# A change to a kernel

A Trainium2 kernel in raw Bass. Each change is traced through the code before it is run; then its result is given, and at the end why.

## The inputs

From the reference program:

~~~python
D_MODEL = 1024
BATCH = 1
SEQ = 1024
DEPTH = 1
DEC_BATCH = 8
DEC_SEQ = 1
PAST_LEN = 8192
PAGE_SIZE = 128
MIX_WIDTH = D_MODEL
LRU_WIDTH = (3 * MIX_WIDTH) // 8
LRU_HEADS = 6
LRU_HEAD_DIM = LRU_WIDTH // LRU_HEADS
CONV_WIDTH = 4
LRU_C = 8.0
MLSTM_WIDTH = (3 * MIX_WIDTH) // 8
MLSTM_HEADS = 4
MLSTM_HEAD_DIM = MLSTM_WIDTH // MLSTM_HEADS
MLSTM_CHUNK = 128
POOL_WIDTH = MIX_WIDTH - LRU_WIDTH - MLSTM_WIDTH
POOL_WINDOWS = (2, 4, 8, 16)
POOL_GROUPS = 4
POOL_GROUP_DIM = POOL_WIDTH // POOL_GROUPS
POOL_BUF = 15
D_FF = 4 * D_MODEL
EPS = 1e-6
IN_COLS = 2 * LRU_WIDTH + 4 * MLSTM_WIDTH + 2 * MLSTM_HEADS + POOL_WIDTH
kernel_name = "hybrid_rglru_mlstm_pool_decode_step"
~~~

The reference program's inputs, by name, type and shape:

~~~text
x_prompt: float32 [1, 1024, 1024]
x_sample: float32 [8, 1, 1024]
state_lru_h: float32 [1, 8, 384]
state_lru_conv: float32 [1, 8, 3, 384]
state_mlstm_C: float32 [1, 8, 4, 96, 96]
state_mlstm_n: float32 [1, 8, 4, 96]
state_mlstm_m: float32 [1, 8, 4]
state_pool: float32 [1, 8, 15, 256]
c_prompt: float32 [1, 1024]
c_sample: float32 [8, 1024]
norm1_g: float32 [1, 1024]
norm2_g: float32 [1, 1024]
w_ada: float32 [1, 1024, 6144]
b_ada: float32 [1, 6144]
w_in: float32 [1, 1024, 2568]
conv_w: float32 [1, 4, 384]
conv_b: float32 [1, 384]
lru_wa: float32 [1, 6, 64, 64]
lru_ba: float32 [1, 6, 64]
lru_wx: float32 [1, 6, 64, 64]
lru_bx: float32 [1, 6, 64]
lru_lam: float32 [1, 384]
mlstm_bi: float32 [1, 4]
mlstm_bf: float32 [1, 4]
mlstm_norm_g: float32 [1, 4, 96]
pool_w: float32 [1, 4, 64, 64]
pool_scale: float32 [1, 4, 64]
w_out: float32 [1, 1024, 1024]
w_ff1: float32 [1, 1024, 4096]
w_ff2: float32 [1, 4096, 1024]
final_g: float32 [1024]
~~~

## The kernel

This version passes the check below. Parts that the changes do not touch are left out, as marked.

~~~python
from contextlib import ExitStack
import numpy as np
import concourse.bass as bass
from concourse import mybir
ALU = mybir.AluOpType
ACT = mybir.ActivationFunctionType
AX_X = mybir.AxisListType.X
F32 = mybir.dt.float32
F32R = mybir.dt.float32r
P = 128
D = 1024
SEQ = 1024
DEC = 8
TOK = SEQ + DEC
CH = TOK // 3
NCH = 3
LAST = CH - DEC
KT = D // P
# ... lines 19 to 21 left out
HEADS, HD = 4, 96
# ... lines 23 to 28 left out
LC = 128
# ... lines 30 to 32 left out
FF_BLOCKS = 4
NADA = 6 * KT
# ... lines 35 to 38 left out
N_MIX = 2 * LRU_T + 3 * ML_T + POOL_T
N_KQO = LRU_T + 3 * ML_T
N_OUT = KT
N_FF = FF_BLOCKS * 2 * KT
OUT_USES = 2 * KT
N_UNITS = N_MIX + OUT_USES + N_FF
# ... lines 45 to 50 stand in the diff
R0 = NADA - N_EARLY_W
_COLS = {}
_at = 0
for _n, _w in (("g1", KT), ("g2", KT), ("gf", KT), ("b_ada", NADA), ("conv_w", LRU_T * CONV), ("conv_b", LRU_T),
# ... lines 55 to 91 left out
    for kt in range(KT):
# ... lines 93 to 96 left out
    for kt in range(KT):
        p.append(("N", 2, kt))
        if kt in (4, 7):
# ... lines 100 to 103 left out
    after = {6: [("G1",)], 7: [("G2",)], 9: [("G3",)], 10: [("LRUC", 0)], 11: [("G4",)],
             12: [("LRUG", 0)], 13: [("LRUA", 0)], 14: [("LRUM", 0)], 15: [("LRUC", 1)],
             17: [("LRUG", 1)], 18: [("LRUA", 1)], 19: [("LRUM", 1)], 20: [("LRUC", 2)],
             22: [("LRUG", 2)], 23: [("LRUA", 2)], 24: [("LRUM", 2)], 25: [("SMA",)],
             26: [("TS",), ("LD", 0)]}
    o = 3 * N_KQO - 3 * ML_T
    for i, at in enumerate((1, 3, 5, 8, 10, 13, 16, 19)):
# ... lines 111 to 113 left out
    for at, steps in ((0, [("SMK",)]), (2, [("SMB", 0)]), (3, [("SMB", 1)]), (7, [("SMB", 2)]), (8, [("SMB", 3)]),
                      (9, [("LDO", 0)]), (10, [("SMC",), ("Y", 0)]), (12, [("Y", 1), ("POOLV", 0)]),
                      (14, [("YS",)]), (15, [("Y", 2), ("POOLV", 1)]), (16, [("Y", 3)]), (17, [("POOL", 0), ("POOLD",)]), (18, [("POOL", 1), ("Y", 4)]),
                      (19, [("Y", 5)]), (21, [("Y", 6)]), (22, [("Y", 7)])):
# ... lines 118 to 131 left out
AUX = ["X0", "X1", "X2", "X3", "X4"]
def dense_use(u, c):
    return ((2 * c + u) % NCH, (2 * c + u) // NCH) if u < 2 else (c, u)
def bank_uses(plan):
    count = {b: 0 for b in AUX}
    use = {}
    def add(key, bank):
        use[key] = (bank, count[bank])
        count[bank] += 1
# ... lines 141 to 150 left out
        elif k in ("G1", "G2", "G3", "G4", "Y", "YS"):
# ... lines 152 to 167 left out
        elif k == "POOL":
            for c in range(NCH):
                add((*s, c), ("X1", "X2")[c % 2])
# ... lines 171 to 176 stand in the diff
        self.sem, self.base, self.off = sem, 0, 0
    @property
    def at(self):
        return self.base + self.off
    def enter(self, i, per):
        self.before, self.per = self.at, per
        self.base, self.off = self.before + i * per, 0
    def leave(self, times):
        assert self.off == self.per, (self.off, self.per)
        self.base, self.off = self.before + times * self.per, 0
# ... lines 187 to 202 left out
def build(nc, I, O):
    plan, raw_seq = plan_mix()
    use = bank_uses(plan)
# ... lines 206 to 210 left out
    P_FF = P_MIX + P_NORM
# ... lines 212 to 216 left out
    PER = NCH * RAW
    N_SQ = NCH * KT
    U_FF = N_MIX + OUT_USES
    SKEW = OUT_USES - N_OUT
    OUT_STEPS = [(m, 0, m) for m in range(KT)] + [(KT + m, c, m) for m in range(KT) for c in (1, 2)]
    OUT_LAST = {v: k for k, (v, _, _) in enumerate(OUT_STEPS)}
    U_LAST = U_FF + (FF_BLOCKS - 1) * 2 * KT
    U_MID, P_MID = U_FF + 2 * KT, P_FF + NCH * KT
    P_LAST = P_FF + (FF_BLOCKS - 1) * NCH * KT
    N_LD_S = 1 + 4 + 2 * (4 + 1) + 1
    with ExitStack() as ctx:
        SLOT = TOK * 4
# ... lines 229 to 233 left out
        def at(name, shape, off, dt=F32):
            return nc.alloc_sbuf_tensor_at(name, shape, dt, offset=off)
        def new(name, shape, dt=F32):
            return at(name, shape, region(int(np.prod(shape[1:])) * 4), dt)
        rH = top[0]
# ... lines 239 to 241 left out
        Y_hi = at("Y_hi", [P, KT, TOK], rY, F32R)
        Y_lo = at("Y_lo", [P, KT, TOK], rY + KT * SLOT, F32R)
        RAWW = new("RAWW", [P, RAW, KT * P])
        W_hi = new("W_hi", [P, 2, KT * P], F32R)
        W_lo = new("W_lo", [P, 2, KT * P], F32R)
        rX = region(KT * SLOT)
        X = at("X", [P, KT, TOK], rX)
        slot = [rY + k * SLOT for k in range(2 * KT)]
        X0T = at("X0T", [P, KT, TOK], rY)
        WV_hi = at("WV_hi", [P, KT, VCOLS], slot[8], F32R)
        XR = [at(f"XR{t}", [P, SEQ + CONV - 1], slot[3 + t]) for t in range(3)]
# ... lines 253 to 258 stand in the diff
        PB = [at(f"PB{j}", [P, TOK], slot[6 + j]) for j in range(2)]
        OUTN = at("OUTN", [P, KT, TOK], rY)
        WV_raw = at("WV_raw", [P, KT, VCOLS], rX)
# ... lines 262 to 279 left out
        rN = region(14 * LC * 4)
        SQ, SS = at("SQ", [P, 2, CH], rN), at("SS", [P, TOK], rN + 2 * CH * 4)
        GT = at("GT", [P, 2, CH], rN)
        CW = KT * (DEC + 1)
        MOD, CTX = new("MOD", [P, NADA, DEC + 1]), new("CTX", [P, CW + 32 - DEC - 1])
# ... lines 285 to 290 stand in the diff
        SG = inx("SG", [P, 3 * ML_T, DEC])
        BDL = at("BDL", [P, 2 * LRU_T, P], slot[0])
        BDP = new("BDP", [P, POOL_T, P])
        UB, UO, UM = new("UB", [P, POOL_T, DEC, PBUF + 1]), new("UO", [P, POOL_T, PBUF]), new("UM", [P, DEC])
        MASK, T8 = inx("MASK", [P, LC]), new("T8", [P, DEC])
# ... lines 296 to 313 left out
        DB = [ctx.enter_context(nc.psum_tensor(f"D{c}", [P, 512], F32)) for c in range(NCH)]
        XB = {n: ctx.enter_context(nc.psum_tensor(n, [P, 512], F32)) for n in AUX}
        def dram(name, shape):
            return nc.dram_tensor(name, shape, F32).ap()
# ... lines 318 to 321 left out
        def col(name, k=0, n=1, p0=0, p1=P):
            a = _COLS[name][0] + k
            return COLS[p0:p1, a:a + n]
# ... lines 325 to 328 left out
        def wide(ap, n):
            return ap.unsqueeze(2).to_broadcast([ap.shape[0], ap.shape[1], n])
        def over(ap, n):
            return ap.unsqueeze(1).to_broadcast([ap.shape[0], n, ap.shape[1]])
# ... lines 333 to 336 left out
        def sem(name):
            return ctx.enter_context(nc.semaphore(name))
        d_full = [sem(f"dense{c}_full") for c in range(NCH)]
        d_free = [sem(f"dense{c}_free") for c in range(NCH)]
        x_full = {b: sem(f"{b}_full") for b in AUX}
        x_free = {b: sem(f"{b}_free") for b in AUX}
        raw_in = [sem(f"raw{r}_in") for r in range(RAW)]
        w_hi_ready, w_lo_ready = sem("w_hi_ready"), sem("w_lo_ready")
        full_ready = sem("full_ready")
        hi_ready, lo_ready = sem("hi_ready"), sem("lo_ready")
# ... lines 347 to 353 stand in the diff
        pool_step = sem("pool_step")
        u_kept, u_small = sem("u_kept"), sem("u_small")
        u1_diff, ada_half = sem("u1_diff"), sem("ada_half")
# ... lines 357 to 374 left out
        ex_ready, ex_exp, cn_ready = sem("ex_ready"), sem("ex_exp"), sem("cn_ready")
        z_ready, z_root, hm_ready = sem("z_ready"), sem("z_root"), sem("hm_ready")
        sma_t, sma_e, sr_stored = sem("sma_t"), sem("sma_e"), sem("sr_stored")
# ... lines 378 to 383 stand in the diff
            return sum(v % 2 == b and kind in KQO for v, (kind, _) in enumerate(UNIT_KIND[:u]))
        def raw_wait(e, key):
            n = raw_at[key]
            e.wait_ge(raw_in[n % RAW], 16 * (n // RAW + 1))
# ... lines 388 to 392 left out
        def load_raw(e, n):
            key = raw_seq[n]
            if key[0] == "ADA":
                w = AH * P
                e.dma_start(RAWW[:, n % RAW, :].rearrange("p (e n) -> p e n", e=2),
                            I["WADA"][2 * key[1]:2 * key[1] + 2, :, key[2] * w:(key[2] + 1) * w].rearrange("e p n -> p e n")
                            ).then_inc(raw_in[n % RAW], 16)
            else:
                u = key[1]
                e.dma_start(RAWW[:, n % RAW, :], I["W"][in_unit(u)]).then_inc(raw_in[n % RAW], 16)
        def raw_used(e, n):
            key = raw_seq[n]
            if key[0] == "W":
                e.wait_ge(w_lo_ready, key[1] + 1)
            elif key[2]:
                wait_full(e, ("ADA", key[1]))
            else:
                e.wait_ge(ada_half, ADA_ORDER.index(key[1]) + 1)
        def mod_ready(e):
            b, n = use[("ADT", NPAIR - 1)]
            e.wait_ge(x_free[b], n + 1)
        def bank(key):
            return XB[use[key][0]]
        def wait_full(e, key):
            b, n = use[key]
            e.wait_ge(x_full[b], n + 1)
        def free(key):
            return x_free[use[key][0]]
        block = ctx.enter_context(nc.Block())
        @block.sync
        def _(sp):
# ... lines 424 to 426 left out
            def load_o(c):
                sp.dma_start(OT[:], o_d.rearrange("(j p) t -> p j t", p=P)[:, :, c * LC:(c + 1) * LC]).then_inc(ld_o, 16)
            sp.dma_start(CTX[:, 0:CW], I["c"].rearrange("p k b -> p (k b)")).then_inc(ld_c, 16)
            sp.dma_start(COLS[:], I["cols"]).then_inc(ld_cols, 16)
            sp.dma_start(IDN[:], I["ident"]).then_inc(ld_idn, 16)
# ... lines 432 to 446 left out
            for s in plan:
# ... lines 448 to 512 left out
                elif k == "SMK":
                    sp.wait_ge(ts_stored, 32)
                    sp.wait_ge(v8_stored, 16)
                    for src, wide_t, t in ((sk_d, K128, K32), (sq_d, Q128, Q32)):
                        for q in range(4):
                            sp.dma_start(wide_t[q::4, :], src.rearrange("b (h d) -> (b h) d", d=HD)).then_inc(ld_s, 16)
                        sp.dma_start(t[:], src.rearrange("b (h d) -> (b h) d", d=HD)).then_inc(ld_s, 16)
# ... lines 520 to 539 left out
            def load_residual(m):
                sp.dma_start(X[:, m, :], I["x"][m * P:(m + 1) * P, :]).then_inc(ld_xres[m], 16)
# ... lines 542 to 546 left out
            sp.wait_ge(x_free[b], n + 1)
# ... lines 548 to 552 left out
            sp.dma_start(O["m_p"], MP[:]).then_inc(out_done, 16)
            sp.wait_ge(h_ready, LRU_T)
            sp.dma_start(O["lru"], OUTL[:]).then_inc(out_done, 16)
            sp.dma_start(O["conv_p"], OUTC[:]).then_inc(out_done, 16)
            sp.dma_start(O["conv_s"], XS[:]).then_inc(out_done, 16)
            sp.wait_ge(u_small, POOL_T)
            sp.dma_start(O["pool_p"], UO[:]).then_inc(out_done, 16)
            sp.dma_start(O["pool_s"], UB[:]).then_inc(out_done, 16)
            for u in range(N_MIX + RAW, U_FF + RAW):
                r = (u + R0) % RAW
                sp.wait_ge(w_lo_ready, u - RAW + 1)
                sp.dma_start(RAWW[:, r, :], I["W"][N_MIX + (u - N_MIX) % KT if u < U_FF else u - SKEW]).then_inc(raw_in[r], 16)
            with sp.Fori(0, N_FF // RAW - 1) as g:
                for j in range(RAW):
                    r = (U_FF + R0 + j) % RAW
# ... lines 568 to 580 stand in the diff
            kind, kt, t0, n = where
            hi, lo = (Y_hi, Y_lo) if kind in ("Y", "Y3") else (H_hi, H_lo)
            if kind in ("Y3", "HS"):
                w = ML_T if kind == "Y3" else KT
                return hi[:, kt:kt + w, t0:t0 + n], lo[:, kt:kt + w, t0:t0 + n], \
# ... lines 586 to 613 left out
        def steps_of(paired=None):
# ... lines 615 to 618 left out
                else:
                    out += [(j, c, c, j) for j in (2 * p, 2 * p + 1) for c in range(NCH)]
            return out
# ... lines 622 to 639 stand in the diff
                nc.gpsimd.tensor_tensor(lo_v, fu_v, hi_v.bitcast(F32), ALU.subtract).then_inc(lo_ready, 1)
            steps = Rise(pool_step)
            def link(ins):
# ... lines 643 to 650 stand in the diff
            nc.gpsimd.memset(SS[:], 0.0).then_inc(ss_zero, 1)
            for s in plan:
                k = s[0]
                if k == "W":
# ... lines 655 to 670 left out
                elif s == ("POOLV", 0):
                    pool.wait_ge(h_ready, LRU_T)
                    for c in range(NCH):
                        pool.wait_ge(d_free[c], u_unit(0) + 1)
# ... lines 675 to 677 left out
                    for e, ((p0, p1), src) in enumerate(zip(HALVES, (PA[0], PB[0]))):
                        link(nc.gpsimd.tensor_scalar(src[p0:p1, 0:SEQ], src[p0:p1, 0:SEQ], col("inv_win", 0, 1, p0, p1), None, ALU.mult))
                        nc.gpsimd.tensor_tensor(U[p0:p1, 0:SEQ], src[p0:p1, 0:SEQ], U[p0:p1, 0:SEQ], ALU.subtract).then_inc(u_diff, 1)
# ... lines 681 to 687 stand in the diff
                        v = parts[q][0]
                        w_lo(g * RAW + (first + v), (first + v + R0) % RAW, (first + v) % 2)
                    if hidden is not None:
# ... lines 691 to 700 stand in the diff
                for kt in kts:
                    lo(*norm2_piece(c, kt))
            for k, (v, c, m) in enumerate(OUT_STEPS):
                u = N_MIX + v + 1
                if k == KT:
                    pool.wait_ge(w_lo_ready, u)
# ... lines 707 to 720 left out
            with pool.Fori(0, FF_BLOCKS - 2) as b:
                with pool.Fori(0, KT // RAW) as g:
                    units(U_MID, b * 4 + g, hidden=g, piece=b * (2 * PER) + g * PER + P_MID)
                with pool.Fori(0, KT // RAW) as g:
                    units(U_MID + KT, b * 4 + g)
            with pool.Fori(0, KT // RAW) as g:
# ... lines 727 to 732 stand in the diff
            def link(ins):
# ... lines 734 to 750 stand in the diff
            def hi_key(key):
                h, _, f = views(key)
                hi(full_at[key], h, f)
            def hi_norm(n, hi_v, lo_v, fu_v, shift, kt):
                if kt >= SHIFTED:
                    hi(n, hi_v, fu_v)
                else:
                    act.wait_ge(full_ready, n + 1)
                    nc.scalar.activation(hi_v, fu_v, ACT.Identity, bias=MOD[:, shift + kt, 0:1])
                    nc.scalar.activation(fu_v, fu_v, ACT.Identity, bias=MOD[:, shift + kt, 0:1]).then_inc(hi_ready, 1)
            def root(norm, c):
                wait_full(act, norm)
                nc.scalar.activation(SS[:, c * CH:(c + 1) * CH], bank(norm)[:, 0:CH], ACT.Sqrt, bias=EPT[:], scale=1.0 / D
                                     ).then_inc(root_ready, 1)
# ... lines 765 to 768 left out
            nc.scalar.activation(LS[:, 0, :], LS[:, 0, :], ACT.Exp, scale=-1.0).then_inc(la, 1)
# ... lines 770 to 772 left out
            for s in plan:
                k = s[0]
                if k == "SQ":
                    _, c, part = s
                    act.wait_ge(ld_x[c], 16)
                    for kt in range(part * KT // 2, (part + 1) * KT // 2):
# ... lines 779 to 781 left out
                        nc.scalar.activation(SQ[:, n % 2, :], X0T[:, kt, c * CH:(c + 1) * CH], ACT.Square).then_inc(sq_ready, 1)
                elif k == "WV":
                    act.wait_ge(ld_wv, 16)
                    k0 = 2 * s[1]
                    nc.scalar.activation(WV_hi[:, k0:k0 + 2, :], WV_raw[:, k0:k0 + 2, :], ACT.Copy).then_inc(wv_hi, 1)
# ... lines 787 to 795 left out
                elif k == "ADA" and s[2]:
# ... lines 797 to 800 left out
                    nc.scalar.activation(ADS[:], bank(key)[:, 0:2 * P], ACT.Copy).then_inc(free(key), 1)
# ... lines 802 to 805 left out
                elif k == "D":
# ... lines 807 to 811 left out
                    src = DB[d][:, 0:CH]
# ... lines 813 to 818 left out
                    elif kind in KQO:
                        n = ML_T * KQO.index(kind) + t
                        fn, scale = (ACT.Sigmoid, 1.0) if kind == "o" else (ACT.Copy, HD ** -0.5 if kind == "k" else 1.0)
# ... lines 822 to 836 left out
                elif k == "LRUG":
                    t = s[1]
                    for g, (dst, bias) in enumerate(((RG, "ba"), (IG, "bx"))):
                        for c in range(NCH):
                            key = (*s, g, c)
                            wait_full(act, key)
                            nc.scalar.activation(dst[:, c * CH:(c + 1) * CH], bank(key)[:, 0:CH], ACT.Sigmoid,
                                                 bias=col(bias, t)).then_inc(free(key), 1)
# ... lines 845 to 847 left out
                elif k == "LRUA":
                    t = s[1]
                    act.wait_ge(lv, 3)
                    nc.scalar.activation(TH[:], RG[:], ACT.Tanh, scale=LS[:, 5, t:t + 1]).then_inc(ah_ready, 1)
                    nc.scalar.activation(AG[:], RG[:], ACT.Exp, scale=LS[:, 4, t:t + 1]).then_inc(ah_ready, 1)
                elif k == "LRUM":
                    t = s[1]
                    act.wait_ge(m2_ready, t + 1)
                    nc.scalar.activation(MU[:], TH[:], ACT.Sqrt).then_inc(mult_ready, 1)
                elif k == "G1":
                    b, n = use[s]
                    act.wait_ge(x_free[b], n + 1)
                    link(nc.scalar.activation(GR[:, R_T, :], GR[:, R_F, :], ACT.Abs))
                    nc.scalar.activation(GR[:, R_T, :], GR[:, R_T, :], ACT.Exp, scale=-1.0).then_inc(ga, 1)
                    act.wait_ge(gv, 1)
                    nc.scalar.activation(GR[:, R_LN, :], GR[:, R_U, :], ACT.Ln).then_inc(ga, 1)
                elif k == "G3":
                    act.wait_ge(nm_ready, 1)
                    nc.scalar.activation(GR[:, R_INT, :], GR[:, R_M, :], ACT.Exp, bias=MPC[:], scale=-1.0).then_inc(int_ready, 1)
                    nc.scalar.activation(GR[:, R_W, :], GR[:, R_A, :], ACT.Exp, bias=GR[:, R_NM, LC - 1:LC]).then_inc(ga, 1)
                    act.wait_ge(gv, 4)
                    nc.scalar.activation(GR[:, R_EM, :], GR[:, R_EM, :], ACT.Exp, scale=-1.0).then_inc(ga, 1)
# ... lines 870 to 872 left out
                elif k == "AB":
                    act.wait_ge(z_ready, s[1] + 1)
                    nc.scalar.activation(SM4[:, 5, :], SM4[:, 4, :], ACT.Sqrt, bias=EPT[:], scale=1.0 / HD).then_inc(z_root, 1)
# ... lines 876 to 880 left out
                elif k == "SMA":
                    act.wait_ge(sma_t, 1)
                    nc.scalar.activation(SR[:, :, 0:2], SR[:, :, 0:2], ACT.Exp).then_inc(sma_e, 1)
                    nc.scalar.activation(SR[:, :, 2], SR[:, :, 3], ACT.Exp, scale=-1.0).then_inc(sma_e, 1)
                elif k == "SMC":
                    act.wait_ge(smc_z, 1)
                    nc.scalar.activation(D32[:, 5:6], D32[:, 4:5], ACT.Sqrt, bias=EPT[0:DEC * HEADS, :], scale=1.0 / HD).then_inc(smc_root, 1)
            def units(first, g, hidden=None, piece=None, square=None, paired=None, between=None):
                parts = next_parts(paired)
                for q, (j, c, bank, v) in enumerate(steps_of(paired)):
                    if q in parts:
                        w, last, use_of = parts[q]
                        w_hi(g * RAW + (first + w), (first + w + R0) % RAW, (first + w) % 2,
                             g * 16 + 16 * ((first + w + R0) // RAW + 1), last, g * RAW + (first - SKEW + use_of + 1))
                    n = g * RAW + (first - SKEW + v + 1)
                    if hidden is not None:
                        act.wait_ge(d_full[bank], n)
# ... lines 898 to 907 stand in the diff
            def out_done(v):
                k = OUT_LAST[v]
                return k % NCH, N_MIX + k // NCH + 1
# ... lines 911 to 917 left out
            for k, (v, c, m) in enumerate(OUT_STEPS):
                if c <= 1:
                    weights(N_MIX + v + 1)
                act.wait_ge(d_free[k % NCH], N_MIX + k // NCH + 1)
                if k >= 2:
                    act.wait_ge(ss_done, k - 1)
                nc.scalar.activation(SQ[:, k % 2, :], X[:, m, c * CH:(c + 1) * CH], ACT.Square).then_inc(sq_ready, 1)
# ... lines 925 to 928 left out
                    highs(0, OUT_NORM[k])
            root(("NORM", 2, 1), 1)
            weights(U_FF + 1)
# ... lines 932 to 940 stand in the diff
                units(U_FF + KT, g)
            with act.Fori(0, FF_BLOCKS - 2) as b:
                with act.Fori(0, KT // RAW) as g:
                    units(U_MID, b * 4 + g, hidden=g, piece=b * (2 * PER) + g * PER + P_MID)
                with act.Fori(0, KT // RAW) as g:
                    units(U_MID + KT, b * 4 + g)
# ... lines 947 to 953 stand in the diff
            V = nc.vector
            def link(ins):
                step.off += 1
                ins.then_inc(dve_step, 1)
                dve.wait_ge(dve_step, step.at)
            def tell(ins, s, n):
                ins.then_inc(s, 1)
                dve.wait_ge(s, n)
            def slot_free(n):
                if not (isinstance(n, int) and n < FUS):
                    dve.wait_ge(lo_ready, n - (FUS - 1))
# ... lines 965 to 975 left out
            V.tensor_reduce(SEL[:], IDN[:].rearrange("p (j i) -> p i j", j=P // 32)[:, 0:DEC + 1, :], AX_X, ALU.add).then_inc(sel_ready, 1)
# ... lines 977 to 1000 left out
            def inverse_root(norm, c):
                dve.wait_ge(root_ready, NORMS.index(norm) + 1)
                link(V.reciprocal(bank(norm)[:, 0:CH], SS[:, c * CH:(c + 1) * CH]))
# ... lines 1004 to 1030 left out
                        dve.sem_inc(free(("NS", s[1])), 1)
# ... lines 1032 to 1139 left out
                    put_free(V.tensor_tensor(KW[:], heads(bank(("KT", c))[:, 0:HEADS * HD]), wide(colh(1, c), HD), ALU.mult), ("KT", c))
# ... lines 1141 to 1260 left out
            def units(first, g, residual=None, hidden=None, piece=None, paired=None, between=None):
                for q, (j, c, bank, v) in enumerate(steps_of(paired)):
                    a, n = c * CH, g * RAW + (first - SKEW + v + 1)
                    if hidden is not None:
                        dve.wait_ge(d_free[bank], n)
                        slot_free(piece + q)
                        V.tensor_tensor(FU[:, FF_SLOT[q], 0:CH], GT[:, q % 2, :], GT[:, q % 2, :], ALU.mult).then_inc(full_ready, 1)
                        continue
                    gate, tiles = residual
                    add_residual(c, bank, n, tiles * RAW + j, tiles * RAW + (gate + j))
                    if between is not None and q >= 6:
                        between(q - 6)
            mod_ready(dve)
            def pieces2(c, kts):
                for kt in kts:
                    normed(X, ("NORM", 2, c), kt, P_MIX + c * KT + kt, 3 * KT, 4 * KT)
                if kt == norm_pieces(c)[-1]:
                    dve.wait_ge(full_ready, P_MIX + c * KT + kt + 1)
                    dve.sem_inc(free(("NORM", 2, c)), 1)
            for k, (v, c, m) in enumerate(OUT_STEPS):
                if k < KT:
                    u = N_MIX + v + 1
                    dve.wait_ge(w_lo_ready, u)
                    dve.wait_ge(w_hi_ready, u + 1)
                    V.tensor_tensor(W_lo[:, u % 2, :], RAWW[:, (u + R0) % RAW, :], W_hi[:, u % 2, :].bitcast(F32),
                                    ALU.subtract).then_inc(w_lo_ready, 1)
# ... lines 1287 to 1309 left out
            step.base, step.off = before + (FF_BLOCKS - 2) * 4 * RAW, 0
            with dve.Fori(0, KT // RAW) as g:
                units(U_LAST, g, hidden=g, piece=g * PER + P_LAST)
            units(U_LAST + KT, 0, residual=(5 * KT, 0))
# ... lines 1314 to 1329 stand in the diff
            def take(key):
                b, n = use[key]
                if n:
                    pe.wait_ge(x_free[b], n)
                return XB[b]
            def done(ins, key):
                ins.then_inc(x_full[use[key][0]], 1)
            def ada(i, half):
                raw = raw_wait(pe, ("ADA", i, half))
# ... lines 1339 to 1348 left out
            def ada_turn(key):
                bk, n = use[("ADA", key[1])]
                pe.wait_ge(x_free[bk], n + 1)
                ps = take(key)
                for e in range(2):
                    one = T.matmul(ps[:, 16 * e:16 * e + DEC + 1], ADS[:, e * P:(e + 1) * P], SEL[:], start=True, stop=True)
                done(one, key)
            def sum_squares(key, c, added, upto):
                pe.wait_ge(added, upto)
# ... lines 1358 to 1365 stand in the diff
                    one = T.matmul(DB[bank][:, 0:CH], w_l, hi[:, kt, a:b], start=False, stop=(kt == KT - 1))
                if k1 == KT:
                    one.then_inc(d_full[bank], 1)
# ... lines 1369 to 1371 left out
            for s in plan:
# ... lines 1373 to 1379 left out
                elif k == "V":
# ... lines 1381 to 1384 left out
                    pe.wait_ge(lo_ready, norm_done((a + m - 1) // CH))
# ... lines 1386 to 1392 left out
                elif k == "D":
                    _, u, c = s
                    if u >= 2:
                        pe.wait_ge(w_lo_ready, u + 1)
                        pe.wait_ge(lo_ready, norm_done(c))
                        pe.wait_ge(d_free[c], u)
                        dense(u % 2, c, H_hi, H_lo, c)
                elif k == "DK":
                    _, u, c, k0, k1 = s
                    d, n = dense_use(u, c)
                    pe.wait_ge(w_lo_ready, u + 1)
                    if n and k0 == 0:
                        pe.wait_ge(d_free[d], n)
                    for kt in range(k0, k1):
                        pe.wait_ge(lo_ready, full_at[("N", c, kt)] + 1)
                        dense(u % 2, c, H_hi, H_lo, d, kt, kt + 1)
                elif k == "G1":
                    b, n = use[("V", NLC)]
                    pe.wait_ge(x_free[b], n + 1)
# ... lines 1412 to 1456 left out
                elif k == "AB":
# ... lines 1458 to 1461 left out
                    else:
                        bk, n = use[("U", c - 1)]
                        pe.wait_ge(x_free[bk], n + 1)
# ... lines 1465 to 1469 left out
                    pe.wait_ge(x_free[bk], n + 1)
# ... lines 1471 to 1474 left out
                elif k == "U":
                    c = s[1]
                    bk, n = use[("KT", c)]
                    pe.wait_ge(x_free[bk], n + 1)
# ... lines 1479 to 1496 left out
                elif k == "POOL":
                    j = s[1]
                    u = N_MIX - LRU_T - POOL_T + j
                    pe.wait_ge((u_diff, u1_diff)[j], 2)
                    pe.wait_ge(u_small, j + 1)
# ... lines 1502 to 1508 stand in the diff
                        pe.wait_ge(w_lo_ready, g * 2 + (first + j + 1))
                    pe.wait_ge(lo_ready, ready(c))
                    pe.wait_ge(d_free[bank], g * 2 + (first - SKEW + v))
                    dense((first + j) % 2, c, hi, lo, bank)
# ... lines 1513 to 1522 stand in the diff
            def ff2(b, u, p, pairs):
                with pe.Fori(*pairs) as g:
                    units(u, b * KT + g, Y_hi, Y_lo, lambda c: b * (2 * PER) + (p + NCH * (KT - 1) + c + 1))
            for k, (v, c, m) in enumerate(OUT_STEPS):
                u = N_MIX + v
                if c <= 1:
                    pe.wait_ge(w_lo_ready, u + 1)
                pe.wait_ge(lo_ready, P_MIX)
                pe.wait_ge(d_free[k % NCH], N_MIX + k // NCH)
# ... lines 1532 to 1537 left out
            ff2(0, U_FF + KT, P_FF, (0, KT // 2))
            with pe.Fori(0, FF_BLOCKS - 2) as b:
                ff1(b, U_MID, (0, KT // 2))
# ... lines 1541 to 1547 stand in the diff
    a = {k: np.ascontiguousarray(v) for k, v in inputs.items()}
    f32 = np.float32
    def units(w):
        k, n = w.shape
        return w.reshape(k // P, P, n // P, P).transpose(2, 1, 0, 3).reshape(n // P, P, (k // P) * P)
# ... lines 1553 to 1562 left out
    W = np.concatenate([units(xr), units(k), units(q), units(o), units(u), units(gr), units(a["w_out"][0])] + mlp)
# ... lines 1564 to 1605 left out
    I = {n[3:]: nc.dram_tensor(n, v.shape, mybir.dt.from_np(v.dtype), kind="ExternalInput").ap() for n, v in arrays.items()}
# ... lines 1607 to 1622 left out
~~~

## The check

Each version is built for the chip and then run in the instruction-level simulator with its race detector on. The run must end, and the outputs must be finite and agree with the reference within bounds. A version can fail by a data race, a semaphore race, a deadlock, NaN or inf, wrong values, a read of memory that it has not written, or a refusal by the build. The simulator fills memory that was never written with NaN and refuses most reads of bytes that still belong to an earlier tile.

## Change 1, to the kernel above

~~~diff
--- before.py
+++ after.py
@@ -45,6 +45,10 @@
 RAW = 4
 FUS = 4
 NEG_BIG = -3.0e38
+SUM_AT = (0, LC, CH - LC)
+POOL_FIN = 2
+POOL_STORED = (4, 6)
+SUM_AFTER = (1, 3, 5)
 N_SP_RAW = 2 * len(ADA_START) + RAW
 SP_AFTER = {7: ("x1",), 9: ("w0",), 12: ("w1",), 15: ("wv", "x2", "w2")}
 N_EARLY_W = 3
@@ -171,6 +175,8 @@
     for n in (2, 3):
         for c in range(NCH):
             add(("NORM", n, c), ("X0", "X1", "X2")[c])
+    for c in range(NCH):
+        add(("SUM", c), "X4")
     return use
 class Rise:
     def __init__(self, sem):
@@ -253,6 +259,10 @@
         XC, RG = at("XC", [P, TOK], slot[6]), at("RG", [P, TOK], slot[7])
         IG, AG, TH = at("IG", [P, TOK], slot[11]), at("AG", [P, TOK], slot[12]), at("TH", [P, TOK], slot[13])
         BT, MU = at("BT", [P, TOK], slot[14]), at("MU", [P, TOK], slot[15])
+        WZ_hi, WZ_lo = (at(f"WZ_{n}", [P, KT * P], rH + k * SLOT, F32R) for k, n in enumerate(("hi", "lo")))
+        DG = [at(f"DG{c}", [P, 3, LC], rH + (2 + c) * SLOT) for c in range(NCH)]
+        XG = [at(f"XG{j}", [P, CH], rH + (5 + j) * SLOT) for j in range(POOL_FIN)]
+        INVS = at("INVS", [P, CH], rH + (5 + POOL_FIN) * SLOT)
         WR = [at(f"WR{u}", [P, KT * P], slot[12 + u]) for u in range(N_EARLY_W)]
         HS = [at(f"HS{t}", [P, TOK], slot[8 + t]) for t in range(3)]
         PA = [at(f"PA{j}", [P, TOK], slot[1 + j]) for j in range(2)]
@@ -285,6 +295,7 @@
         CTS = at("CTS", [P, CW], rH)
         ADS, SEL = new("ADS", [P, 2 * P]), new("SEL", [P, DEC + 1])
         COLS, IDN, ONE = new("COLS", [P, NCOLS]), new("IDN", [P, P]), new("ONE", [P, P])
+        RT = new("RT", [P, 2, NCH, 3])
         EPT, LS = new("EPT", [P, 1]), new("LS", [P, 6, LRU_T])
         XS, OUTC = new("XS", [P, LRU_T, DEC, CONV]), new("OUTC", [P, LRU_T, CONV - 1])
         OUTL = new("OUTL", [P, LRU_T, DEC + 1])
@@ -347,7 +358,7 @@
         sq_ready, ss_done = sem("sq_ready"), sem("ss_done")
         ss1_done = sem("ss1_done")
         root_ready = sem("root_ready")
-        NORMS = [("NS", c) for c in range(NCH)] + [("NORM", n, c) for n in (2, 3) for c in range(NCH)]
+        NORMS = [("NS", c) for c in range(NCH)] + [("NORM", 2, c) for c in range(NCH)]
         ss_zero = sem("ss_zero")
         act_step, dve_step = sem("act_step"), sem("dve_step")
         ld_x = [sem(f"ld_x{c}") for c in range(NCH)]
@@ -378,6 +389,9 @@
         ld_st, ld_s, ld_bdl = sem("ld_state"), sem("ld_s"), sem("ld_bdl")
         smb_h, h_stored, ld_h32 = sem("smb_h"), sem("h_stored"), sem("ld_h32")
         smc_z, smc_root, smc_y, y_stored, ld_y8 = (sem(n) for n in ("smc_z", "smc_root", "smc_y", "y_stored", "ld_y8"))
+        inv_done = sem("inv_done")
+        diag_ready, inv_kept, scaled = sem("diag_ready"), sem("inv_kept"), sem("scaled")
+        fin_pool = sem("fin_pool")
         fin_ready, out_done = sem("fin_ready"), sem("out_done")
         c_out, s_out = sem("c_out"), sem("s_out")
         def st_count(u, b):
@@ -568,13 +582,19 @@
                     sp.wait_ge(w_lo_ready, g * RAW + (U_FF + j + 1))
                     sp.dma_start(RAWW[:, r, :], I["W"][bass.ds(g * RAW + (U_FF - SKEW + RAW + j), 1)].rearrange("a p n -> p (a n)")
                                  ).then_inc(raw_in[r], 16)
-            sp.wait_ge(w_lo_ready, N_UNITS - RAW + 1)
-            sp.dma_start(RAWW[:, (N_UNITS + R0) % RAW, :], I["W"][N_UNITS - SKEW - 1]).then_inc(raw_in[(N_UNITS + R0) % RAW], 16)
             y_v = O["y"].rearrange("(k p) t -> p k t", p=P)
-            for c in range(NCH):
+            def store(kt, c):
+                sp.dma_start(y_v[:, kt, c * CH:(c + 1) * CH], OUTN[:, kt, c * CH:(c + 1) * CH]).then_inc(out_done, 16)
+            for c in range(NCH - 1):
                 for kt in range(KT):
                     sp.wait_ge(fin_ready, c * KT + kt + 1)
-                    sp.dma_start(y_v[:, kt, c * CH:(c + 1) * CH], OUTN[:, kt, c * CH:(c + 1) * CH]).then_inc(out_done, 16)
+                    store(kt, c)
+            for kt in range(POOL_FIN, KT):
+                sp.wait_ge(fin_ready, (NCH - 1) * KT + kt - POOL_FIN + 1)
+                store(kt, NCH - 1)
+                if kt in POOL_STORED:
+                    sp.wait_ge(fin_pool, POOL_STORED.index(kt) + 1)
+                    store(POOL_STORED.index(kt), NCH - 1)
             sp.wait_ge(s_out, 32)
             sp.wait_ge(out_done, 16 * (7 + NCH * KT))
         def piece_views(where, f):
@@ -622,18 +642,19 @@
         def next_parts(paired):
             out = {}
             for p in range(2):
-                if p or paired != 0:
+                if paired != p:
                     out[6 * p] = (2 * p + 1, NCH - 1, 2 * p - 1)
-                out[6 * p + 5 if p == paired else 6 * p + 3] = (2 * p + 2, 1 if p == paired else NCH - 1, 2 * p + (p == paired))
+                if p != 1 or paired != 1:
+                    out[6 * p + 5 if p == paired else 6 * p + 3] = (2 * p + 2, 1 if p == paired else NCH - 1, 2 * p + (p == paired))
             return out
-        WOVEN = ([], [], [], range(0, 3), range(3, 6), range(6, KT))
         OUT_NORM = {KT + 3 + i: range(i, i + 1) for i in range(KT)}
         FF_SLOT = [(P_FF + q) % FUS for q in range(PER)]
         @block.gpsimd
         def _(pool):
             def w_lo(u, raw, s, src=None):
                 pool.wait_ge(w_hi_ready, u + 1)
-                nc.gpsimd.tensor_tensor(W_lo[:, s, :], RAWW[:, raw, :] if src is None else src[:], W_hi[:, s, :].bitcast(F32),
+                hi_v, lo_v = (WZ_hi[:], WZ_lo[:]) if s is None else (W_hi[:, s, :], W_lo[:, s, :])
+                nc.gpsimd.tensor_tensor(lo_v, RAWW[:, raw, :] if src is None else src[:], hi_v.bitcast(F32),
                                         ALU.subtract).then_inc(w_lo_ready, 1)
             def lo(n, hi_v, lo_v, fu_v):
                 pool.wait_ge(hi_ready, n + 1)
@@ -643,8 +664,8 @@
                 steps.off += 1
                 ins.then_inc(pool_step, 1)
                 pool.wait_ge(pool_step, steps.at)
-            def add_square(n, c, s):
-                pool.wait_ge(sq_ready, n + (N_SQ + 1))
+            def add_square(n, c, s, square=None):
+                pool.wait_ge(sq_ready, (n if square is None else square) + (N_SQ + 1))
                 nc.gpsimd.tensor_tensor(SS[:, c * CH:(c + 1) * CH], SS[:, c * CH:(c + 1) * CH], SQ[:, s, :],
                                         ALU.add).then_inc(ss_done, 1)
                 pool.wait_ge(ss_done, n + 1)
@@ -681,7 +702,7 @@
                         pool.wait_ge(u_diff, e + 1)
             def clear():
                 nc.gpsimd.memset(SS[:], 0.0).then_inc(ss_zero, 1)
-            def units(first, g, hidden=None, piece=None, square=None, paired=None, between=None):
+            def units(first, g, hidden=None, piece=None, square=None, paired=None):
                 parts = next_parts(paired)
                 for q, (j, c, _, _) in enumerate(steps_of(paired)):
                     if q in parts:
@@ -691,10 +712,13 @@
                         f = hidden * RAW + j
                         lo(piece + q, tile(Y_hi, f, c * CH, (c + 1) * CH),
                            tile(Y_lo, f, c * CH, (c + 1) * CH), FU[:, FF_SLOT[q], 0:CH])
+                    if q == 5 and paired == 1:
+                        w_lo(N_UNITS - 1, (N_UNITS - 1 + R0) % RAW, None)
                     if square is not None:
-                        add_square(square + q, c, q % 2)
-                    if between is not None and q >= 6:
-                        between(q - 6)
+                        if paired != 1 or q < 6:
+                            add_square(square + q, c, q % 2)
+                        elif q % 2 == 0:
+                            add_square(square + 6 + c, c, 0, square + q)
             clear()
             pool.wait_ge(ss_zero, 2)
             def lows(c, kts):
@@ -727,6 +751,10 @@
                 units(U_LAST, g, hidden=g, piece=g * PER + P_LAST)
             units(U_LAST + KT, 0, square=N_SQ)
             units(U_LAST + KT, 1, square=N_SQ + PER, paired=1)
+            pool.wait_ge(scaled, POOL_FIN)
+            pool.wait_ge(inv_kept, 1)
+            for kt in range(POOL_FIN):
+                nc.gpsimd.tensor_tensor(OUTN[:, kt, (NCH - 1) * CH:], XG[kt][:], INVS[:], ALU.mult).then_inc(fin_pool, 1)
         @block.scalar
         def _(act):
             step = Rise(act_step)
@@ -734,17 +762,20 @@
                 step.off += 1
                 ins.then_inc(act_step, 1)
                 act.wait_ge(act_step, step.at)
-            def w_hi(u, raw, s, landed, bank=NCH - 1, uses=None):
+            def w_hi(u, raw, s, landed, bank=NCH - 1, uses=None, to=None):
                 if raw is None:
                     act.wait_ge(ld_w[u], 16)
                 else:
                     act.wait_ge(raw_in[raw], landed)
-                if uses is None and u >= 2:
+                if to is not None:
+                    pass
+                elif uses is None and u >= 2:
                     bank, n = dense_use(u - 2, NCH - 1)
                     act.wait_ge(d_full[bank], n + 1)
                 elif uses is not None:
                     act.wait_ge(d_full[bank], uses)
-                nc.scalar.activation(W_hi[:, s, :], WR[u][:] if raw is None else RAWW[:, raw, :], ACT.Copy).then_inc(w_hi_ready, 1)
+                nc.scalar.activation(W_hi[:, s, :] if to is None else to[:], WR[u][:] if raw is None else RAWW[:, raw, :],
+                                     ACT.Copy).then_inc(w_hi_ready, 1)
             def hi(n, hi_v, fu_v):
                 act.wait_ge(full_ready, n + 1)
                 nc.scalar.activation(hi_v, fu_v, ACT.Copy).then_inc(hi_ready, 1)
@@ -898,10 +929,17 @@
                         act.wait_ge(full_ready, piece + (q - 1))
                         nc.scalar.activation(GT[:, q % 2, :], DB[bank][:, 0:CH], ACT.Relu).then_inc(d_free[bank], 1)
                         hi(piece + q, tile(Y_hi, hidden * RAW + j, c * CH, (c + 1) * CH), FU[:, FF_SLOT[q], 0:CH])
+                    if q == 5 and paired == 1:
+                        u = N_UNITS - 1
+                        w_hi(u, (u + R0) % RAW, None, 16 * ((u + R0) // RAW + 1), to=WZ_hi)
                     if square is not None:
                         act.wait_ge(d_free[bank], n)
-                        if square + q >= 2:
+                        if paired != 1 or q < 8:
                             act.wait_ge(ss_done, square + (q - 1))
+                        elif q % 2 == 0:
+                            act.wait_ge(ss_done, square + 6 + c)
+                        else:
+                            wait_full(act, ("SUM", c - 1))
                         nc.scalar.activation(SQ[:, q % 2, :], tile(X, g * RAW + j, c * CH, (c + 1) * CH), ACT.Square).then_inc(sq_ready, 1)
                     if between is not None and q >= 6:
                         between(q - 6)
@@ -932,9 +970,15 @@
             highs(1, norm_pieces(1))
             root(("NORM", 2, 2), 2)
             highs(2, norm_pieces(2))
-            def roots(n, k):
-                for c in {2: (0,), 4: (1,), 5: (2,)}.get(k, ()):
-                    root(("NORM", n, c), c)
+            def last_roots(k):
+                if k in SUM_AFTER:
+                    c = SUM_AFTER.index(k)
+                    wait_full(act, ("SUM", c))
+                    nc.scalar.activation(RT[:, 0, c, :], bank(("SUM", c))[:, 0:3], ACT.Sqrt, bias=EPT[:], scale=1.0 / D
+                                         ).then_inc(free(("SUM", c)), 1)
+                if k == 3:
+                    for kt in range(POOL_FIN):
+                        nc.scalar.activation(XG[kt][:], X[:, kt, (NCH - 1) * CH:], ACT.Copy, scale=col("gf", kt)).then_inc(scaled, 1)
             for g in range(KT // RAW):
                 units(U_FF, g, hidden=g, piece=g * PER + P_FF, paired=0 if g == 0 else None)
             with act.Fori(0, KT // RAW) as g:
@@ -947,7 +991,9 @@
             with act.Fori(0, KT // RAW) as g:
                 units(U_LAST, g, hidden=g, piece=g * PER + P_LAST)
             units(U_LAST + KT, 0, square=N_SQ)
-            units(U_LAST + KT, 1, square=N_SQ + PER, paired=1, between=lambda k: roots(3, k))
+            units(U_LAST + KT, 1, square=N_SQ + PER, paired=1, between=last_roots)
+            wait_full(act, ("NORM", 3, NCH - 1))
+            nc.scalar.activation(INVS[:], bank(("NORM", 3, NCH - 1))[:, 0:CH], ACT.Copy).then_inc(inv_kept, 1)
         @block.vector
         def _(dve):
             step = Rise(dve_step)
@@ -1314,16 +1360,29 @@
             def final(c, kts):
                 for kt in kts:
                     a, b = c * CH, (c + 1) * CH
+                    wait_full(dve, ("NORM", 3, c))
                     V.scalar_tensor_tensor(out=OUTN[:, kt, a:b], in0=X[:, kt, a:b], scalar=col("gf", kt), in1=bank(("NORM", 3, c))[:, 0:CH],
                                            op0=ALU.mult, op1=ALU.mult).then_inc(fin_ready, 1)
+            def inverse_diagonal(c):
+                b, n = use[("SUM", c)]
+                dve.wait_ge(x_free[b], n + 1)
+                tell(V.reciprocal(RT[:, 1, c, :], RT[:, 0, c, :]), inv_done, c + 1)
+                V.tensor_tensor(DG[c][:], over(IDN[:], 3), wide(RT[:, 1, c, :], LC), ALU.mult).then_inc(diag_ready, 1)
             def after_last(k):
-                if k == 2:
-                    inverse_root(("NORM", 3, 0), 0)
-                final(0, WOVEN[k])
+                if k == 1:
+                    inverse_diagonal(0)
+                elif k == 2:
+                    final(0, range(6))
+                elif k == 3:
+                    final(0, range(6, KT))
+                    inverse_diagonal(1)
+                elif k == 4:
+                    final(1, range(6))
+                elif k == 5:
+                    final(1, range(6, KT))
             units(U_LAST + KT, 1, residual=(5 * KT, 1), paired=1, between=after_last)
-            for c in range(1, NCH):
-                inverse_root(("NORM", 3, c), c)
-                final(c, range(KT))
+            inverse_diagonal(NCH - 1)
+            final(NCH - 1, range(POOL_FIN, KT))
         @block.tensor
         def _(pe):
             T = nc.tensor
@@ -1358,8 +1417,9 @@
                 ps = take(key)
                 done(T.matmul(ps[:, 0:CH], ONE[:], SS[:, c * CH:(c + 1) * CH], start=True, stop=True), key)
             def dense(s, c, hi, lo, bank, k0=0, k1=KT):
+                w_his, w_los = (WZ_hi, WZ_lo) if s is None else (W_hi[:, s, :], W_lo[:, s, :])
                 for kt in range(k0, k1):
-                    w_h, w_l = W_hi[:, s, kt * P:(kt + 1) * P], W_lo[:, s, kt * P:(kt + 1) * P]
+                    w_h, w_l = w_his[:, kt * P:(kt + 1) * P], w_los[:, kt * P:(kt + 1) * P]
                     a, b = c * CH, (c + 1) * CH
                     T.matmul(DB[bank][:, 0:CH], w_h, hi[:, kt, a:b], start=(kt == 0), stop=False)
                     T.matmul(DB[bank][:, 0:CH], w_h, lo[:, kt, a:b], start=False, stop=False)
@@ -1502,7 +1562,7 @@
                     for c in range(NCH):
                         key = (*s, c)
                         done(T.matmul(take(key)[:, 0:CH], BDP[:, j, :], ST[u % 2][:, c * CH:(c + 1) * CH], start=True, stop=True), key)
-            def units(first, g, hi, lo, ready, paired=False, norm=None, norm_late=None):
+            def units(first, g, hi, lo, ready, paired=False, norm_late=None):
                 for k in range(2 * NCH):
                     j, c, bank, v = (k % 2, k // 2, k % 3, k // 3) if paired else (k // 3, k % 3, k % 3, k // 3)
                     if k == 0 or k == (1 if paired else NCH):
@@ -1513,10 +1573,6 @@
                     if norm_late is not None and k == 0:
                         key, late_c, upto = norm_late
                         sum_squares(key, late_c, ss_done, upto)
-                    if norm is not None and k in norm[2]:
-                        n, base, at = norm
-                        done_c = at.index(k)
-                        sum_squares(("NORM", n, done_c), done_c, ss_done, base + NCH * (KT - 2) + 2 * (done_c + 1))
             def ff1(b, u, pairs):
                 with pe.Fori(*pairs) as g:
                     units(u, b * KT + g, H_hi, H_lo, lambda c: P_MIX + norm_done(c))
@@ -1541,7 +1597,36 @@
                 ff2(b, U_MID + KT, P_MID, (0, KT // 2))
             ff1(0, U_LAST, (0, KT // 2))
             ff2(0, U_LAST + KT, P_LAST, (0, KT // 2 - 1))
-            units(U_LAST + KT, KT // 2 - 1, Y_hi, Y_lo, lambda c: P_LAST + NCH * (KT - 1) + c + 1, paired=True, norm=(3, N_SQ, (2, 4, 5)))
+            def column_sums(c):
+                pe.wait_ge(ss_done, N_SQ + NCH * (KT - 2) + c + 1)
+                pe.wait_ge(sq_ready, 2 * N_SQ + NCH * (KT - 2) + 2 * c + 2)
+                ps = take(("SUM", c))
+                for i, off in enumerate(SUM_AT):
+                    T.matmul(ps[:, i:i + 1], SS[:, c * CH + off:c * CH + off + LC], ONE[:, 0:1], start=True, stop=False)
+                    one = T.matmul(ps[:, i:i + 1], SQ[:, 1, off:off + LC], ONE[:, 0:1], start=False, stop=True)
+                done(one, ("SUM", c))
+            def spread(c):
+                pe.wait_ge(diag_ready, c + 1)
+                ps = take(("NORM", 3, c))
+                T.matmul(ps[:, 0:2 * LC], ONE[:], DG[c][:, 0:2, :].rearrange("p a n -> p (a n)"), start=True, stop=True)
+                done(T.matmul(ps[:, 2 * LC:CH], ONE[:], DG[c][:, 2, 3 * LC - CH:], start=True, stop=True), ("NORM", 3, c))
+            u = N_UNITS - 2
+            for k in range(2 * NCH):
+                j, c, bank_of, v = k % 2, k // 2, k % NCH, k // NCH
+                if c == 0:
+                    pe.wait_ge(w_lo_ready, u + j + 1)
+                pe.wait_ge(lo_ready, P_LAST + NCH * (KT - 1) + c + 1)
+                pe.wait_ge(d_free[bank_of], u - SKEW + v)
+                s = None if j else u % 2
+                if j == 0 and c:
+                    dense(s, c, Y_hi, Y_lo, bank_of, 0, KT // 2)
+                    column_sums(c - 1)
+                    dense(s, c, Y_hi, Y_lo, bank_of, KT // 2, KT)
+                    spread(c - 1)
+                else:
+                    dense(s, c, Y_hi, Y_lo, bank_of)
+            column_sums(NCH - 1)
+            spread(NCH - 1)
 def kernel(**inputs):
     import concourse.bacc as bacc
     from concourse.bass_utils import run_bass_kernel_spmd
~~~

### Trace

1. The diff in order.
- Constants SUM_AT=(0,128,216), POOL_FIN=2, POOL_STORED, SUM_AFTER; three ("SUM",c) uses on X4.
- New views over rH: WZ_hi/WZ_lo (slots 0, 1), DG (2 to 4), XG (5, 6), INVS (7). New RT tile, NORMS cut to norm 2, five semaphores.
- SP: the dummy load of unit N_UNITS goes; the stores of chunk 2 are reordered.
- `next_parts` drops entries for paired=1; unit N_UNITS-1 goes to WZ.
- Pool: only even squares added at the end; two final products. Act: SUM roots, XG, INVS.
- DVE: diagonals and finals. PE: the last pair unrolled with `column_sums` and `spread`.

2. Sizes. CH=344, SLOT=4128. WZ needs 4096 bytes, DG 1536, XG and INVS 1376, so each fits one slot. RT needs 72 bytes. SUM_AT covers 0..127, 128..255 and 216..343. `3 * LC - CH` is 40, so the last spread piece is 88 columns, into 256..343, and DG column 40 is token 216+40=256. The maps agree.

3. Does dropping the SP load starve a unit? The Fori's last trip, g=14, j=3, loads u=U_FF+63=N_UNITS-1. The dropped load was for N_UNITS, whose `w_hi` came from the old key 11 of `next_parts`. For paired=1 the keys are now 0 and 3 (units N_UNITS-3 and N_UNITS-2), plus the q==5 line for N_UNITS-1. For paired=0 and None the dictionary is unchanged. `16 * ((u + R0) // RAW + 1)` equals the old g*16 form for g=1. Counts stay one per unit.

4. Are the rH bytes still being read when WZ is written? The last reader of H is `ff1(0, U_LAST, ...)`. Act's hidden loop executes `act.wait_ge(d_full[bank], n)` for every use before reaching the last units, so WZ_hi is behind it. Pool writes WZ_lo after `w_hi_ready`. DG is written by DVE after residual waits on later uses of the same banks; MATMULs complete in program order. XG and INVS are Act's own later writes. PE waits `u + j + 1` = N_UNITS before reading WZ.

5. Squares, g=1, square=36. Pool at q=0..5 raises ss_done to 42. At q=6, 8, 10 it adds n=42, 43, 44, waiting for sq_ready 67, 69, 71; ss_done becomes 43, 44, 45. Odd q leaves kt=7 in SQ[:,1]. Act q=8 waits for ss_done 43 (slot 0 read), q=10 for 44. Act q=9 and 11 wait for SUM 0 and SUM 1, which read slot 1. q=7 waits for 42, the add of q=5. No overwrite is exposed.

6. `column_sums(c)` waits ss_done 43, 44, 45 and sq_ready 68, 70, 72. Act's q=7, 9, 11 give exactly those. Each column's start and accumulate pair is complete before the next start clears bits in X4, so the sums survive. The split dense keeps its open group in another bank.

7. Does the chain cycle? At k=2 PE does half, waits for sq 68 and ss 43, both fed by k=0 and 1. Act's `last_roots(1)` takes SUM 0 and frees X4; DVE's `after_last(1)` inverts and raises diag_ready. PE finishes k=2, then `spread(0)`. DVE's `after_last(2)` waits for NORM 3,0, after k=2's residual. At k=4 PE needs sq 70: Act q=9 needs k=3's residual, which DVE performs before `inverse_diagonal(1)`. Act's `last_roots(3)` takes SUM 1 before q=10. The last round needs only k=4 and k=5. There is no cycle. Whether every earlier X4 use is freed rests on omitted lines; the take is by the bank's count.

8. Values. RT[:,0,c,i] holds sqrt(sum/D+eps) for token SUM_AT[i]+partition. `tell` orders the reciprocal before the DG product. `over` and `wide` both give [128,3,128]. ONE.T @ DG spreads the inverse over partitions, provided ONE is all ones, as its norm use requires. Legal: fp32 matmuls, Act scale as a [P,1] pointer, and GpSimd reads only SBUF (XG, INVS).

9. OUTN overlaps Y_hi. `final(0)` writes columns 0..343 after DVE met the d_full of k=0 and 1; `final(1)` comes after k=3. Pool's two writes wait for `inv_kept`, which follows NORM 3,2 full, after all dense work. XG reads X kt 0 and 1, chunk 2, whose d_free Act met in g=0.

10. Stores: chunks 0 and 1 use fin_ready up to 16; chunk 2 waits 17..22 for kt 2..7. Pool's pieces wait for fin_pool 1 and 2. That is 24 stores, matching `out_done`.

11. X2 at the end: Act's `INVS[:], bank(("NORM", 3, NCH - 1))` and DVE's `final(NCH - 1, range(POOL_FIN, KT))` both read the bank after the same full count. Are they ordered? No line orders them. The Trainium skill's PSUM page says two engines on one bank and quadrant collide on the chip, reads against reads included, and that a race may return wrong data. No byte is written by either, so in a detector that tracks writers this is not a conflicting pair. It remains the open risk.

12. Weighing. Weights, squares, X4 turns, aliases and stores all close. The riskiest new access is the unordered read pair on X2: both reads are closed against the writer by `wait_full`, but not against each other. The forecast is a pass, with a PSUM bank conflict there as the chief alternative.

Verdict before the run: it passes the check (chance of passing: 66 in 100).

### Result

The version failed with a data race.

~~~text
PsumBankConflict: PSUM bank conflict (core 0): Activation READ(X2) and the earlier DVE READ(X2) both use PSUM bank 5, partitions 0-31, and nothing orders them: the earlier instruction is DVE instruction #811 and engine Activation is only synchronized with DVE instructions through #805.
Prior Instruction I-5289 : DVE TensorScalarPtr wait:S[X2_full]>=23 out=[dt.float32@OUTN_87_set+7912:[[8256, 128], [1, 344]]] in=[dt.float32@X_56_set+7912:[[8256, 128], [1, 344]], dt.float32@COLS_120_set+23:[[157, 128], [1, 1]], dt.float32@X2_set:[[512, 128], [1, 344]]] op0=AluOpType.mult reverse0=False op1=AluOpType.mult reverse1=False apply_transpose=False is_tensor_scalar_addr=False is_scalar_tensor_tensor=True is_tensor_tensor_scan=False negate_second_output=False  update:S[fin_ready]++1
Current Instruction I-3023 : ACT Activation wait:S[X2_full]>=23 out=[dt.float32@INVS_76_set:[[344, 128], [1, 344]]] in=[dt.float32@X2_set:[[512, 128], [1, 344]], 0, 1, 0] func=ActivationFunctionType.Copy  update:S[inv_kept]++1
~~~

## Trying a fix

Step 11 found this: PSUM bank 5 is X2, I-3023 is the INVS copy, and I-5289 (#811) is the kt=7 `final` product (7912 = 7*1032 + 688). Both wait only for X2_full>=23. DVE must wait for `inv_kept`; this keeps Pool's early start.

~~~diff
--- before.py
+++ after.py
@@ -1383,4 +1383,5 @@
             units(U_LAST + KT, 1, residual=(5 * KT, 1), paired=1, between=after_last)
             inverse_diagonal(NCH - 1)
+            dve.wait_ge(inv_kept, 1)
             final(NCH - 1, range(POOL_FIN, KT))
         @block.tensor
~~~

Act's copy raises `inv_kept` on completion, so all six DVE reads of X2 follow it. Act needs only the spread, whose `diag_ready` DVE raises before the new wait, so no cycle arises. The semaphore has one increment, and Pool's wait for it is unchanged. The other two NORM 3 banks are read by DVE alone, and X4 by Act alone. The remaining risk is a fault in Pool's products or the last stores, whose counts close. Chance of passing: 90 in 100.

The patched version passed the check.

The run confirms that the new wait removes the conflict and that the outputs agree; the patched version was not run on a chip. The patch cures the fault: DVE starts its six chunk 2 products on X2 only after Act's copy has completed. It gives up the overlap of that copy with those products. The split of chunk 2 between Pool and DVE stays, since Pool's two products read only SBUF.

## Why change 1 failed

The deciding rule comes from the message and the Trainium skill's PSUM page: accesses by two engines to one bank and 32-partition quadrant conflict when nothing orders them, reads against reads included. Before the change, Act's `root` read the bank first, and `inverse_root` waited for `root_ready`; after that only DVE used it.

A chip would be harmed whenever the two reads overlap: the same page reports `PSUM_COLLISION`, status 1004 and mostly wrong data for the readers. This kernel on a chip: not run.

The trace in hindsight. Step 11 had the pair, the missing order and the rule that counts reads against reads. It then assumed a detector "that tracks writers" and called the pair no conflict. No printed line supports that. The list of failures names a data race without limiting it to written bytes, and the rule just cited answers the question without any byte being written. Step 12 rightly said that the two reads are not closed against each other, yet it forecast a pass.

Step 5 holds: Act's q=7 wait for `square + (q - 1)`, 42, covers the add of q=5, the last read of slot 1 before it.

To carry over. When a change gives a PSUM bank a second reader on another engine, check that something orders the two readers against each other; a shared wait on the producer does not, and unordered reads by two engines in one bank and quadrant are a conflict.
